# A change to a kernel

A Trainium2 kernel in raw Bass. Each change is traced through the code before it is run; then its result is given, and at the end why.

## The inputs

From the reference program:

~~~python
D_MODEL = 2048
BATCH = 1
SEQ = 256
DEPTH = 1
CHUNK = 64
Q_BLOCK = 128
MLA_HEADS = 16
QK_NOPE = 128
QK_ROPE = 64
V_HEAD = D_MODEL // MLA_HEADS
Q_LORA = 512
KV_LORA = 256
ROPE_THETA = 10000.0
CONV_CH = 1024
CONV_WIDTH = 31
MEM_LEN = 256
MEM_HEADS = 4
MEM_HEAD_DIM = D_MODEL // MEM_HEADS
D_FF = ((-(-8 * D_MODEL // 3)) + 255) // 256 * 256
N_IN = Q_LORA + KV_LORA + QK_ROPE + 2 * CONV_CH + 2 * D_MODEL
EPS = 1e-6
NEG_INF = -1e30
kernel_name = "hybrid_mla_conformer_gated_block"
_drawn_inputs = setup_inputs
def setup_inputs(seed: int = 0) -> dict:
    key = jax.random.key(seed)
    ks = jax.random.split(key, 32)
    f32 = jnp.float32
    L = DEPTH
    def w(k, shape, fan_in):
        return jax.random.normal(k, shape, f32) * (fan_in ** -0.5)
    def gain(k, shape):
        return 1.0 + 0.02 * jax.random.normal(k, shape, f32)
    def bias(k, shape):
        return 0.02 * jax.random.normal(k, shape, f32)
    x = jax.random.normal(ks[0], (BATCH, SEQ, D_MODEL), f32)
    mem = jax.random.normal(ks[1], (BATCH, MEM_LEN, D_MODEL), f32)
    offset = jax.random.randint(ks[2], (BATCH, 1), 0, 4096, dtype=jnp.int32)
    positions = (offset + jnp.arange(SEQ, dtype=jnp.int32)[None, :]).astype(jnp.int32)
    return {
        "x": x,
        "mem": mem,
        "positions": positions,
        "norm_mix": gain(ks[3], (L, D_MODEL)),
        "w_in": w(ks[4], (L, D_MODEL, N_IN), D_MODEL),
        "b_conv_in": bias(ks[5], (L, 2 * CONV_CH)),
        "norm_cq": gain(ks[6], (L, Q_LORA)),
        "w_uq": w(ks[7], (L, Q_LORA, MLA_HEADS * (QK_NOPE + QK_ROPE)), Q_LORA),
        "norm_ckv": gain(ks[8], (L, KV_LORA)),
        "w_ukv": w(ks[9], (L, KV_LORA, MLA_HEADS * (QK_NOPE + V_HEAD)), KV_LORA),
        "w_dw": w(ks[10], (L, CONV_WIDTH, CONV_CH), CONV_WIDTH),
        "b_dw": bias(ks[11], (L, CONV_CH)),
        "ln_conv_g": gain(ks[12], (L, CONV_CH)),
        "ln_conv_b": bias(ks[13], (L, CONV_CH)),
        "w_pw2": w(ks[14], (L, CONV_CH, D_MODEL), CONV_CH),
        "b_pw2": bias(ks[15], (L, D_MODEL)),
        "w_o": w(ks[16], (L, D_MODEL, D_MODEL), D_MODEL),
        "norm_cross": gain(ks[17], (L, D_MODEL)),
        "norm_mem": gain(ks[18], (L, D_MODEL)),
        "w_q_mem": w(ks[19], (L, D_MODEL, D_MODEL), D_MODEL),
        "w_kv_mem": w(ks[20], (L, D_MODEL, 2 * D_MODEL), D_MODEL),
        "w_o_mem": w(ks[21], (L, D_MODEL, D_MODEL), D_MODEL),
        "norm_ffn": gain(ks[22], (L, D_MODEL)),
        "w_gate": w(ks[23], (L, D_MODEL, D_FF), D_MODEL),
        "w_up": w(ks[24], (L, D_MODEL, D_FF), D_MODEL),
        "w_down": w(ks[25], (L, D_FF, D_MODEL), D_FF),
        "norm_final": gain(ks[26], (D_MODEL,)),
    }
def setup_inputs(seed=0):
    import zlib
    import numpy as np
    out = dict(_drawn_inputs(seed))
    spreads = {}
    factors = {'norm_mix': 6.791,
     'b_conv_in': 7.061,
     'norm_cq': 8.0,
     'norm_ckv': 8.0,
     'b_dw': 3.741,
     'ln_conv_g': 6.968,
     'ln_conv_b': 7.746,
     'b_pw2': 4.701,
     'norm_cross': 8.0,
     'norm_mem': 8.0,
     'norm_ffn': 4.021,
     'norm_final': 2.896}
    for name, (base, spread) in spreads.items():
        noise = np.random.default_rng([zlib.crc32(name.encode()), seed]).standard_normal(out[name].shape)
        drawn = base * np.exp(spread * noise) if base else spread * noise
        out[name] = __import__('jax').numpy.asarray(drawn.astype(out[name].dtype))
    for name, factor in factors.items():
        out[name] = (out[name] * factor).astype(out[name].dtype)
    return out
~~~

## The kernel

This version passes the check below. Parts that the changes do not touch are left out, as marked.

~~~python
import math
from contextlib import ExitStack
import numpy as np
import concourse.bass as bass
from concourse import mybir
F32 = mybir.dt.float32
F32R = mybir.dt.float32r
I32 = mybir.dt.int32
ACT = mybir.ActivationFunctionType
ALU = mybir.AluOpType
AX = mybir.AxisListType
ds = bass.ds
P = 128
TOK = 256
NB = TOK // P
D = 2048
DK = D // P
CH = 512
Q_LORA, KV_LORA, ROPE, NOPE, VH = 512, 256, 64, 128, 128
# ... lines 20 to 27 left out
MEM_SCALE = float(D // MEM_HEADS) ** -0.5
# ... lines 29 to 32 left out
TW = 1024
# ... lines 34 to 36 left out
COL_G = COL_U + 2 * CONV_CH
T_A, T_B, T_C = 0, 16, 48
T_E, T_D, T_F = 144, 208, 224
T_G, T_H, T_I, T_J = 256, 288, 320, 496
# ... lines 41 to 48 stand in the diff
VECS = [("norm_mix", 16), ("norm_cross", 16), ("norm_mem", 16), ("norm_ffn", 16),
        ("b_conv_in", 16), ("norm_cq", 4), ("norm_ckv", 2), ("b_dw", 8), ("ln_conv_g", 8), ("ln_conv_b", 8)]
ROW, _n = {}, 0
for _name, _rows in VECS:
# ... lines 53 to 55 left out
def program(nc, x, memT, positions, vecs, w_in, w_uq, w_ukv, w_dwT, w_pw2, b_pw2, w_o, w_q_mem, w_kv_mem,
# ... lines 57 to 64 left out
    with ctx:
        def sb(stack, name, shape, dt=F32):
            return stack.enter_context(nc.sbuf_tensor(name, shape, dt))
        def sem(name):
            return ctx.enter_context(nc.semaphore(name))
# ... lines 70 to 77 left out
        row_bc = sb(row_age, "row_bc", [P, D])
# ... lines 79 to 87 left out
        turns = sb(ctx, "turns", [P, 2, NB, 32])
# ... lines 89 to 102 left out
        xs = sb(ctx, "xs", [P, NB, D])
# ... lines 104 to 113 left out
        gates = sb(early, "gates", [P, NB, 2 * D])
# ... lines 115 to 135 left out
        crossT = [sb(later, f"crossT{j}", [P, DK, TOK], F32R) for j in range(2)]
        middle = ExitStack()
        oT = [sb(middle, f"oT{j}", [P, DK, TOK], F32R) for j in range(2)]
        memV = sb(middle, "memV", [P, NB, D])
# ... lines 140 to 144 left out
        x_f = [sb(middle, "x_f", [P, 4, TOK])[:, :, :], row_bc[:, 0:4 * TOK].rearrange("p (k t) -> p k t", t=TOK)]
# ... lines 146 to 167 left out
        turned = sem("turned")
# ... lines 169 to 202 left out
        m_scores, m_max0, m_max, m_exp, m_inv = (sem(n) for n in
            ("m_scores", "m_max0", "m_max", "m_exp", "m_inv"))
        m_norm, m_turned, m_out, m_pv, o_hi, o_done = (sem(n) for n in
            ("m_norm", "m_turned", "m_out", "m_pv", "o_hi", "o_done"))
        key_hi, key_lo, val_hi, val_lo, m_out_hi = (sem(n) for n in
            ("key_hi", "key_lo", "val_hi", "val_lo", "m_out_hi"))
        x_new, x_turned, x_gained, x_hi_out, x_lo_out = (sem(n) for n in
            ("x_new", "x_turned", "x_gained", "x_hi_out", "x_lo_out"))
        silu_done, act_turned, act_hi_out, act_lo_out = (sem(n) for n in
            ("silu_done", "act_turned", "act_hi_out", "act_lo_out"))
        x_done = sem("x_done")
        table_loaded = sem("table_loaded")
# ... lines 215 to 217 left out
        def vcol(name, k):
            return vecT[:, ds(k + ROW[name], 1)] if not isinstance(k, int) else \
                vecT[:, ROW[name] + k:ROW[name] + k + 1]
        def cols(start, n):
            return slice(start, start + n) if isinstance(start, int) else ds(start, n)
# ... lines 223 to 230 left out
        def _(sp):
            def tile(base, t, src, kt, n, ahead=0):
# ... lines 233 to 235 left out
                dst = raw[:, s, 0:kt * n].rearrange("p (k n) -> p k n", k=kt)
                sp.dma_start(dst, src).then_inc(raw_full[s], 16)
            def x_piece(lo, hi, done):
                sp.dma_start(xs[:, :, lo:hi], x_v[:, :, lo:hi]).then_inc(done, 16)
# ... lines 240 to 265 left out
            for n_chunks, col0, first in ((3, D, T_E), (4, 0, T_E + 24)):
# ... lines 267 to 270 left out
            for t in range(8):
                tile(T_E + 56, t, wkv_v[:, 2 * t:2 * t + 2, D + 3 * CH:2 * D], 2, CH)
            for w_v, n_chunks, n_tiles, first in ((wpw_v, 4, 4, T_D), (wo_v, 4, 8, T_F),
                                                  (wq_v, 4, 8, T_G), (wom_v, 4, 8, T_H)):
# ... lines 275 to 288 left out
            for b in range(NB):
                for c, ready, n in ((2, y_right, 1), (0, y_left, 1), (3, y_right, 2)):
                    at = slice(c * CH, (c + 1) * CH)
                    sp.wait_ge(ready, 2 * b + n)
                    sp.dma_start(out_v[:, b, at], xs[:, b, at]).then_inc(y_out, 16)
            sp.wait_ge(y_out, 128)
        @block.tensor
        def _(pe):
# ... lines 297 to 318 left out
            def turn_group(q, bank, blocks):
# ... lines 320 to 323 left out
                ins.then_inc(turned, 1)
            def turn_stage(q, fills):
                pe.wait_ge(stage_full, fills)
                for g in range(2):
                    turn_group(q, g, [stage[:, b, (2 * g + k) * P:(2 * g + k + 1) * P]
                                      for k in range(2) for b in range(NB)])
            def operand_ready(q):
                pe.wait_ge(turned_out[0], q + 1)
                pe.wait_ge(turned_out[1], q + 1)
# ... lines 333 to 479 left out
            def kv_products(base, chunk):
                pe.wait_ge(lo_done, base + 12)
                pe.wait_ge(acc_free[0], chunk)
                for h in range(2):
                    o = acc[:, 0, h * TOK:(h + 1) * TOK]
                    at = slice(h * (NOPE + VH), h * (NOPE + VH) + NOPE)
# ... lines 486 to 566 left out
            def pointwise(c, first):
                for t in range(4):
# ... lines 569 to 571 left out
                    if t == 2 and not first:
                        turn_stage(c + (Q_D - 1), 2 * c + 2 * S_D)
            pointwise(0, True)
            with pe.Fori(1, 4) as c:
                pointwise(c, False)
# ... lines 577 to 587 stand in the diff
                products(T_F, t, 8, mixT, 2 * t, 2, CH, C_F)
                if t == 2:
                    turn_stage(Q_D + 3, 2 * (S_D + 4))
            with pe.Fori(1, 4) as c:
                x_update(c, T_F, C_F, mixT)
            def mem_queries(h):
                turn_stage(Q_G + h - 2, 2 * (S_G + h + 1))
            def mem_scores(h):
                if h < 2:
                    pe.wait_ge(mq_lo, h + 1)
                else:
                    operand_ready(Q_G + h - 2)
# ... lines 600 to 619 left out
            def mem_values(h):
# ... lines 621 to 624 left out
                for g, bank in enumerate((ov, xt)):
                    for m in range(2):
                        for kb in range(2):
                            o = bank[:, m * TOK:(m + 1) * TOK]
                            at = slice((2 * g + m) * P, (2 * g + m + 1) * P)
                            mm(o, val_h[1][:, kb, at], probs_mT[0][:, kb, :], start=kb == 0, stop=False)
                            mm(o, val_h[0][:, kb, at], probs_mT[1][:, kb, :], start=False, stop=False)
# ... lines 632 to 641 stand in the diff
                    if c == 3 and t == 0:
                        mem_queries(2)
                    if c > 1 and t == 1:
                        mem_scores(c - 2)
# ... lines 646 to 653 left out
            for t in range(8):
                if t % 2 == 0:
                    pe.wait_ge(o_done, t + 2)
                products(T_H, t, 8, oT, 2 * t, 2, CH, C_H)
# ... lines 658 to 663 left out
                    mem_probs_turn(3)
                if t == 4:
                    mem_values(3)
# ... lines 667 to 676 stand in the diff
                for t in range(8):
                    products(i * 16 + T_I, t, 8, crossT, 2 * t, 2, CH, 2 * i + C_I)
                for t in range(8):
                    products(i * 16 + (T_I + 8), t, 8, crossT, 2 * t, 2, CH, 2 * i + (C_I + 1))
# ... lines 681 to 687 left out
            def last_tiles(base):
                for b, half in ((0, None), (1, 0), (1, 1)):
                    n = CH if half is None else CH // 2
                    o = acc[:, b, :] if half is None else tp[:, half, 0:n]
                    for t in range(20, 24):
# ... lines 693 to 696 left out
                        for k in range(kt):
                            hi, lo = (actT[j][:, k0 + k, b * P:(b + 1) * P] for j in range(2))
                            at = k * CH + (half or 0) * n
                            whi, wlo = w_hi[:, s, at:at + n], w_lo[:, s, at:at + n]
# ... lines 701 to 716 left out
        def _(act):
# ... lines 718 to 729 left out
            def turned_hi_part(g, count, dst, gain=None, scale=1.0):
                act.wait_ge(turned, count)
                if gain is None:
                    fn(dst[0].rearrange("p k t -> p (k t)"), tp[:, g, :], ACT.Copy, scale=scale)\
                        .then_inc(turned_hi, 1)
                else:
                    for k in range(2):
                        ins = fn(dst[k], tp[:, g, k * TOK:(k + 1) * TOK], ACT.Copy, scale=gain[k])
                    ins.then_inc(turned_hi, 1)
            def sum_squares(n, norm, b, c, src, scale=None):
# ... lines 740 to 742 left out
                fn(junk[:, 0:src.shape[-1]], src, ACT.Square,
                   accum_out=sq[:, norm, b, cols(c, 1)], **kw).then_inc(square_sum, 1)
# ... lines 745 to 756 left out
            def x_hi(g, name, count):
                turned_hi_part(g % 2, count, [mixT[0][:, 2 * g + k, :] for k in range(2)],
                               gain=[vcol(name, 2 * g + k) for k in range(2)])
# ... lines 760 to 786 left out
            for t in range(8):
# ... lines 788 to 791 left out
                if t == 2:
                    for g in range(2):
                        turned_hi_part(g, 2 * Q_CQ + g + 1, [cqT[0][:, 2 * g + k, :] for k in range(2)],
                                       gain=[vcol("norm_cq", 2 * g + k) for k in range(2)])
                if t == 7:
                    act.wait_ge(turned, 2 * Q_CQ + 2)
# ... lines 798 to 806 left out
            def sigmoid_turned(c, q):
                for g in range(2):
                    act.wait_ge(turned, 2 * q + g + 1)
# ... lines 810 to 814 left out
            for c in range(4):
                for t in range(8):
                    if t == 7:
                        if c == 0:
                            act.wait_ge(turned, 2 * Q_CKV + 2)
# ... lines 820 to 829 left out
                    if c == 0 and t == 5:
                        turned_hi_part(0, 2 * Q_CKV + 1, [ckvT[0][:, k, :] for k in range(2)],
                                       gain=[vcol("norm_ckv", k) for k in range(2)])
                    if c == 0 and t == 5:
                        act.wait_ge(turned, 2 * Q_CKV + 2)
# ... lines 835 to 848 left out
            def queries_out(p, q, first):
                act.wait_ge(turned, 2 * q + 1)
# ... lines 851 to 853 left out
                act.wait_ge(turned, 2 * q + 2)
                fn(qrT[:, :], tp[:, 1, 0:TOK], ACT.Copy).then_inc(turned_out[1], 1)
            def rotary_out(p, q, first):
                if not first:
                    act.wait_ge(scores_ready, 2 * p)
                for b in range(NB):
                    act.wait_ge(turned, 2 * q + (b + 1))
# ... lines 861 to 883 left out
            def operand_hi(g):
                dst, k0 = mem_rows(g)
# ... lines 886 to 888 left out
            def gate_and_pair(i, nth, parity=0, last=False):
                first = nth == 0
                for t in range(12):
# ... lines 892 to 908 left out
                    if t == 10:
# ... lines 910 to 913 left out
                        for b, dst in enumerate((knT[:, :, :].rearrange("p h t -> p (h t)"),
                                                 v_pair[parity][:, :, :, :].rearrange("p b h d -> p (b h d)"))):
                            acc_full(b, i * 3 + (C_C + 2), i * 12 + (T_C + 12))
                            fn(dst, acc[:, b, :], ACT.Copy).then_inc(kv_ready, 1)
# ... lines 918 to 939 left out
            def to_stage(chunk, last_tile, fills, read, before, norm):
                act.wait_ge(read, before)
                for b in range(NB):
                    acc_full(b, chunk, last_tile)
                    fn(stage[:, b, :], acc[:, b, :], ACT.Copy, scale=rfac[:, norm, b:b + 1]).then_inc(stage_full, 1)
                    act.wait_ge(stage_full, fills + (b + 1))
                    act.sem_inc(acc_free[b], 1)
            def keys_out(c, chunk, last_tile):
                for b in range(NB):
                    acc_full(b, chunk, last_tile)
                    fn(xs[:, b, cols(c * CH, CH)], acc[:, b, :], ACT.Copy, scale=rfac[:, R_MEM, b:b + 1])\
# ... lines 951 to 953 left out
            def values_out(c, chunk, last_tile):
                for b in range(NB):
                    acc_full(b, chunk, last_tile)
                    fn(memV[:, b, cols(c * CH, CH)], acc[:, b, :], ACT.Copy, scale=rfac[:, R_MEM, b:b + 1])\
# ... lines 958 to 984 left out
            for t in range(8):
# ... lines 986 to 990 left out
                if t == 5:
                    for j in range(CT):
# ... lines 993 to 995 left out
                        ins = fn(conv[:, j, :], bank[:, (j % 2) * TOK:(j % 2 + 1) * TOK], ACT.Silu,
                                 scale=vcol("ln_conv_g", j), bias=vcol("ln_conv_b", j)).then_inc(silu_ready, 1)
# ... lines 998 to 1009 left out
            def merged_hi(c, q, count):
                for g in range(2):
                    turned_hi_part(g, count + (g + 1), [mixT[0][:, cols(c * 4 + 2 * g, 2), :]], scale=0.5)
            def pointwise(c, first):
                for t in range(4):
                    split_hi(c * 4 + T_D, t + 4)
                    if t == 2 and not first:
                        merged_hi(c - 1, None, 2 * c + (2 * Q_D - 2))
# ... lines 1018 to 1028 stand in the diff
                    sum_squares(z + b, norm, b, c, stage[:, b, :])
            def x_part_hi(c, done, gain):
                act.wait_ge(x_turned, done + 1)
                for k in range(4):
                    ins = fn(x_f[done % 2][:, k, :], x_f[done % 2][:, k, :], ACT.Copy, scale=vcol(gain, c * 4 + k))
                ins.then_inc(x_gained, 1)
                act.wait_ge(x_gained, done + 1)
                fn(crossT[0][:, cols(c * 4, 4), :], x_f[done % 2], ACT.Copy).then_inc(x_hi_out, 1)
            def x_update(c, tile0, done, s0, z0, norm, gain):
                for t in range(8):
                    split_hi(c * 8 + tile0, t + 4)
                    if t == 6:
                        x_part_hi(c - 1, c + (done - 1), gain)
                    if t == 7:
                        x_squares(c, 2 * c + 2 * s0, 2 * c + z0, norm)
            for t in range(8):
                split_hi(T_F, t + 4)
                if t == 2:
                    merged_hi(3, None, 2 * (Q_D + 3))
                if t == 7:
                    x_squares(0, 2 * S_F, Z_F, R_CROSS)
            for c in range(1, 4):
                x_update(c, T_F, 0, S_F, Z_F, R_CROSS, "norm_cross")
            def mem_queries_hi(h):
                if h > 0:
                    act.wait_ge(m_scores, h)
                if h < 2:
                    act.wait_ge(mq_turned, h + 1)
                    fn(memqT[0][:, :, :], x_f[0], ACT.Copy).then_inc(mq_hi, 1)
                else:
                    for g in range(2):
                        turned_hi_part(g, 2 * (Q_G + h - 2) + (g + 1), [memqT[0][:, 2 * g:2 * g + 2, :]])
# ... lines 1061 to 1083 left out
                if h > 0:
                    act.wait_ge(m_pv, 2 * h)
                fn(val_h[0][:, :, :], memV[:, :, h * CH:(h + 1) * CH], ACT.Copy).then_inc(val_hi, 1)
            for t in range(8):
# ... lines 1088 to 1101 stand in the diff
                        to_stage(c + C_G, c * 8 + (T_G + 8), 2 * c + 2 * S_G,
                                 *((mq_turned, c) if c < 3 else (turned, 2 * (Q_G + 1))), R_CROSS)
                    split_hi(c * 8 + T_G, t + 4)
                    if c == 3 and t == 1:
# ... lines 1106 to 1125 left out
            for t in range(8):
                if t == 0:
                    mem_probs_hi(2)
                split_hi(T_H, t + 4)
# ... lines 1130 to 1136 left out
                if t == 3:
                    mem_probs_hi(3)
                if t == 4:
                    mem_out_hi(3)
# ... lines 1141 to 1147 stand in the diff
                for b in range(NB):
                    acc_full(b, chunk, last_tile)
                    fn(silu_g[:, b, :], acc[:, b, :], ACT.Silu, scale=rfac[:, R_FFN, b:b + 1])\
                        .then_inc(silu_done, 1)
                    act.wait_ge(silu_done, 2 * n + (b + 1))
                    act.sem_inc(acc_free[b], 1)
            def act_hi(n):
                act.wait_ge(act_turned, n + 1)
                fn(actT[0][:, cols(n * 4, 4), :], act_f[:, :, :], ACT.Copy).then_inc(act_hi_out, 1)
# ... lines 1157 to 1167 stand in the diff
                        silu_out(2 * i + C_I, i * 16 + (T_I + 8), i)
                    split_hi(i * 16 + T_I, t + 4)
                    if t == 9:
                        act_hi(i - 1)
            def down(c, first, end):
# ... lines 1173 to 1177 left out
                for b in range(NB) if not end else ():
                    act.wait_ge(x_done, 2 * c + (b + 1))
                    sum_squares(2 * c + (Z_J + b), R_FIN, b, c, xs[:, b, cols(c * CH, CH)], scale=D ** -0.5)
# ... lines 1181 to 1184 left out
            for b in range(NB):
                act.wait_ge(x_done, 7 + b)
                if b == 0:
                    sum_squares(6 + Z_J, R_FIN, 0, 3, xs[:, 0, 3 * CH:], scale=D ** -0.5)
                else:
                    act.wait_ge(square_sum, 7 + Z_J)
                    fn(junk[:, 0:CH // 2], xs[:, 1, 3 * CH:3 * CH + CH // 2], ACT.Square, scale=D ** -0.5,
                       accum_out=sq_half[:, :]).then_inc(square_sum, 1)
                    act.wait_ge(x_done, 9)
                    sum_squares(8 + Z_J, R_FIN, 1, 3, xs[:, 1, 3 * CH + CH // 2:], scale=D ** -0.5)
                act.wait_ge(gained, 3)
                act.wait_ge(r_final, b + 1)
                for c in range(2):
                    at = slice(c * CH, (c + 1) * CH)
                    fn(xs[:, b, at], xs[:, b, at], ACT.Copy, scale=rfac[:, R_FIN, b:b + 1]).then_inc(y_left, 1)
# ... lines 1200 to 1202 left out
        def _(dve):
            V = nc.vector
            def split_lo(base, t, width=TW):
                s = t % RING
                dve.wait_ge(hi_done, base + (t + 1))
                V.tensor_tensor(w_lo[:, s, 0:width], raw[:, s, 0:width], w_hi[:, s, 0:width].bitcast(F32),
                                ALU.subtract).then_inc(lo_done, 1)
# ... lines 1210 to 1214 left out
            def turned_lo_part(g, count, dst, gain=None, scale=1.0):
                dve.wait_ge(turned_hi, count)
                if gain is None:
                    V.scalar_tensor_tensor(out=dst[1][0].rearrange("p k t -> p (k t)"), in0=tp[:, g, :], scalar=scale,
                                           in1=dst[0][0].rearrange("p k t -> p (k t)").bitcast(F32),
                                           op0=ALU.mult, op1=ALU.subtract).then_inc(turned_out[g], 1)
                else:
                    for k in range(2):
                        ins = V.scalar_tensor_tensor(out=dst[1][k], in0=tp[:, g, k * TOK:(k + 1) * TOK],
                                                     scalar=gain[k], in1=dst[0][k].bitcast(F32),
                                                     op0=ALU.mult, op1=ALU.subtract)
                    ins.then_inc(turned_out[g], 1)
            sums = [0]
            def mean_square(norm, n, parts, count):
                dve.wait_ge(square_sum, count)
                if parts > 1:
                    V.tensor_reduce(ssum[:, norm, :], sq[:, norm, :, 0:parts], AX.X, ALU.add).then_inc(sums_step, 1)
                    sums[0] += 1
                    dve.wait_ge(sums_step, sums[0])
                    src = ssum[:, norm, :]
                else:
                    src = sq[:, norm, :, 0:1].rearrange("p b o -> p (b o)")
                V.tensor_scalar(mean_sq[:, norm, :], src, 1.0 / n, EPS, ALU.mult, ALU.add).then_inc(ms_ready, 1)
            dve.wait_ge(vec_in, 16)
            def x_lo(g, name, count):
                turned_lo_part(g % 2, count, [[mixT[j][:, 2 * g + k, :] for k in range(2)] for j in range(2)],
                               gain=[vcol(name, 2 * g + k) for k in range(2)])
            x_lo(0, "norm_mix", 1)
            for done, ready, half in ((hi_head, lo_head, slice(0, CH)), (hi_done, lo_done, slice(CH, TW))):
                dve.wait_ge(done, 1)
                V.tensor_tensor(w_lo[:, 0, half], raw[:, 0, half], w_hi[:, 0, half].bitcast(F32),
                                ALU.subtract).then_inc(ready, 1)
# ... lines 1247 to 1249 left out
            for t in range(16):
# ... lines 1251 to 1264 left out
                if t == 10:
                    for g in range(2):
                        turned_lo_part(g, H_CQ + g + 1, [[cqT[j][:, 2 * g + k, :] for k in range(2)] for j in range(2)],
                                       gain=[vcol("norm_cq", 2 * g + k) for k in range(2)])
# ... lines 1269 to 1301 left out
            for c in range(4):
                for t in range(8):
# ... lines 1304 to 1306 left out
                    if c == 0 and t == 5:
                        turned_lo_part(0, H_CKV + 1, [[ckvT[j][:, k, :] for k in range(2)] for j in range(2)],
                                       gain=[vcol("norm_ckv", k) for k in range(2)])
# ... lines 1310 to 1318 left out
            def taps(j, w0, w1, before, turns=()):
                turns = list(turns)
# ... lines 1321 to 1378 left out
            def operand_lo(g):
                dst, k0 = mem_rows(g)
# ... lines 1381 to 1394 left out
            def gate_and_pair(i, nth, last=False):
                first = nth == 0
                for t in range(12):
# ... lines 1398 to 1420 left out
                    at = share_first if first else share_last if last else share
                    turns = range(*(0, 0) if (last if t > 9 else first) else (turn_next if t > 9 else turn_now).get(t, (0, 0)))
# ... lines 1423 to 1460 left out
            with dve.Fori(2, 4) as c:
                for t in range(8):
                    split_lo(c * 8 + T_E, t + 4)
                    late_taps(c, t)
            for t in range(8):
                split_lo(T_E + 32, t + 4)
# ... lines 1467 to 1481 left out
            for t in range(8):
                split_lo(T_E + 40, t + 4)
                if t in (1, 2):
# ... lines 1485 to 1487 left out
                    for h in range(2):
                        V.tensor_scalar(ln_tok[:, b, h * CH:(h + 1) * CH], banks[b][h], bn2[:, b, 0:1],
                                        rfac[:, R_LN, b:b + 1], ALU.subtract, ALU.mult).then_inc(ln_ready, 1)
                key_turns((14, 16, 16, 16, 18, 20, 22, 24)[t], (16, 16, 16, 18, 20, 22, 24, 26)[t])
            for t in range(8):
                split_lo(T_E + 48, t + 4)
                if t in (1, 3):
                    g = t // 2
                    dve.wait_ge(convT_hi, g + 1)
                    V.tensor_tensor(convT[1][:, 4 * g:4 * g + 4, :], conv[:, 4 * g:4 * g + 4, :],
                                    convT[0][:, 4 * g:4 * g + 4, :].bitcast(F32), ALU.subtract).then_inc(convT_lo, 1)
                key_turns((26, 29, 29, 31, 31, 34, 36, 39)[t], (29, 29, 31, 31, 34, 36, 39, 41)[t])
            for t in range(8):
                split_lo(T_E + 56, t + 4)
                key_turns((41, 43, 46, 48, 51, 53, 56, 58)[t], (43, 46, 48, 51, 53, 56, 58, 60)[t])
            def bias_added(b, c, chunk, last_tile, free):
                if free is not None:
                    dve.wait_ge(turned, free)
                acc_full(b, chunk, last_tile)
                V.tensor_tensor(stage[:, b, :], acc[:, b, :], row_bc[:, cols(c * CH, CH)], ALU.add)\
                    .then_inc(acc_free[b], 1)
            def merge(c, chunk, before):
                for b in range(NB):
                    dve.wait_ge(acc_free[b], chunk + 1)
                    V.scalar_tensor_tensor(out=stage[:, b, :], in0=gates[:, b, cols(c * CH + D, CH)], scalar=1.0,
                                           in1=stage[:, b, :], op0=ALU.add, op1=ALU.mult).then_inc(pw_step, 1)
                for b in range(NB):
                    dve.wait_ge(pw_step, before + (b + 1))
                    V.tensor_tensor(stage[:, b, :], stage[:, b, :], gates[:, b, cols(c * CH, CH)], ALU.add)\
                        .then_inc(stage_full, 1)
            def merged_lo(c, count):
                for g in range(2):
                    turned_lo_part(g, count + (g + 1),
                                   [[mixT[j][:, cols(c * 4 + 2 * g, 2), :]] for j in range(2)], scale=0.5)
            dve.wait_ge(branch_a, PAIRS)
            def pointwise(c, first, free):
                for t in range(4):
# ... lines 1525 to 1528 left out
                    split_lo(c * 4 + T_D, t + 4)
# ... lines 1530 to 1532 left out
                        key_turns(60 + t, 61 + t)
                if not first:
                    merged_lo(c - 1, 2 * c + (H_D - 2))
                merge(c, c + C_D, 2 * c)
# ... lines 1537 to 1559 stand in the diff
                    dve.wait_ge(turned, free)
                if turns is not None:
                    dve.wait_ge(x_turned, turns)
                if copied is not None:
                    dve.wait_ge(x_new, copied)
                    dve.wait_ge(square_sum, squared)
                acc_full(b, chunk, last_tile)
                V.tensor_tensor(stage[:, b, :], acc[:, b, :], xs[:, b, cols(c * CH, CH)], ALU.add)\
                    .then_inc(stage_full, 1)
                dve.wait_ge(stage_full, fills + (b + 1))
                dve.sem_inc(acc_free[b], 1)
            dve.wait_ge(x_back, 64)
            for t in range(8):
                for b in range(NB) if t == 6 else ():
                    new_x(b, 0, C_F, T_F + 8, 2 * S_F, 2 * (Q_D + 4))
                split_lo(T_F, t + 4)
                if t == 2:
                    merged_lo(3, H_D + 6)
            for c in range(1, 4):
                for t in range(8):
                    for b in range(NB) if t == 6 else ():
                        new_x(b, c, c + C_F, c * 8 + (T_F + 8), 2 * c + 2 * S_F, turns=c,
# ... lines 1582 to 1587 stand in the diff
                    dve.wait_ge(x_lo_out, 3)
                    if h > 0:
                        dve.wait_ge(mq_lo, h)
                at = (0, 4, 8, 12, 16, 16, 16, 16, 16) if h == 0 else (0, 4, 8, 10, 13, 16, 16, 16, 16)
                for n in range(at[t], at[t + 1]):
                    i, j = n // 4, n % 4
                    src = stage[32 * i:32 * i + 32, :, :].rearrange("p b (k c) -> p b k c", c=P)
                    dst = x_f[0][32 * j:32 * j + 32, :, :].rearrange("p k (b t) -> p b k t", b=NB)
                    ins = V.transpose(dst[:, :, :, 32 * i:32 * i + 32], src[:, :, :, 32 * j:32 * j + 32])
                if at[t] < 16 and at[t + 1] == 16:
                    ins.then_inc(mq_turned, 1)
            def mem_queries_lo(h):
                if h < 2:
                    dve.wait_ge(mq_hi, h + 1)
                    V.tensor_tensor(memqT[1][:, :, :], x_f[0], memqT[0][:, :, :].bitcast(F32), ALU.subtract)\
                        .then_inc(mq_lo, 1)
                else:
                    dve.wait_ge(m_scores, h)
                    for g in range(2):
                        turned_lo_part(g, 2 * (h - 2) + (H_G + g + 1), [[memqT[j][:, 2 * g:2 * g + 2, :]] for j in range(2)])
# ... lines 1608 to 1622 left out
            def mem_probs_lo(h):
                dve.wait_ge(m_out_hi, h + 1)
                hi, lo = (probs_mT[j][:, :, :].rearrange("p k t -> p (k t)") for j in range(2))
                V.tensor_tensor(lo, sc[:, 1, :], hi.bitcast(F32), ALU.subtract).then_inc(m_out, 1)
            def mem_out_lo(h):
                for g, bank in enumerate((ov, xt)):
                    dve.wait_ge(o_hi, 2 * h + (g + 1))
                    hi, lo = (oT[j][:, h * 4 + 2 * g:h * 4 + 2 * g + 2, :].rearrange("p k t -> p (k t)") for j in range(2))
                    V.tensor_tensor(lo, bank[:, :], hi.bitcast(F32), ALU.subtract).then_inc(o_done, 1)
            def keys_lo(h):
                dve.wait_ge(key_hi, h + 1)
                V.tensor_tensor(key_h[1][:, :, :], memKT[:, h * 4:h * 4 + 4, :], key_h[0][:, :, :].bitcast(F32),
                                ALU.subtract).then_inc(key_lo, 1)
            def values_lo(h):
                dve.wait_ge(val_hi, h + 1)
# ... lines 1638 to 1652 stand in the diff
                    if c == 3 and t == 1:
                        mem_max(1)
                        mem_queries_lo(2)
                    if c == 2 and t == 1:
# ... lines 1657 to 1678 left out
            for t in range(8):
                for b in range(NB) if t == 6 else ():
                    new_x(b, 0, C_H, T_H + 8, 2 * S_H, 2 * (Q_G + 2))
# ... lines 1682 to 1686 left out
                split_lo(T_H, t + 4)
# ... lines 1688 to 1694 left out
                    mem_probs_lo(3)
                if t == 4:
                    mem_out_lo(3)
# ... lines 1698 to 1710 stand in the diff
                                       in1=silu_g[:, b, :], op0=ALU.mult, op1=ALU.mult).then_inc(stage_full, 1)
                dve.wait_ge(stage_full, 2 * n + (2 * S_I + b + 1))
                dve.sem_inc(acc_free[b], 1)
            def act_turn(t, n):
                if t == 0:
                    dve.wait_ge(stage_full, 2 * n + (2 * S_I + 2))
                if t < 8:
                    for i, j in ((2 * t // 4, 2 * t % 4), ((2 * t + 1) // 4, (2 * t + 1) % 4)):
                        src = stage[32 * i:32 * i + 32, :, :].rearrange("p b (k c) -> p b k c", c=P)
                        dst = act_f[32 * j:32 * j + 32, :, :].rearrange("p k (b t) -> p b k t", b=NB)
                        ins = V.transpose(dst[:, :, :, 32 * i:32 * i + 32], src[:, :, :, 32 * j:32 * j + 32])
                    if t == 7:
                        ins.then_inc(act_turned, 1)
                if t == 10:
                    dve.wait_ge(act_hi_out, n + 1)
# ... lines 1726 to 1741 stand in the diff
                        gated_up(b, i, 2 * i + (C_I + 1), i * 16 + (T_I + 16))
                    split_lo(i * 16 + T_I, t + 4)
                    act_turn(t, i - 1)
            def down(c, first, end):
                for t in range(24):
                    for b in range(NB) if t == 22 and not end else ():
                        acc_full(b, c + C_J, c * 24 + (T_J + 24))
                        V.tensor_tensor(xs[:, b, cols(c * CH, CH)], acc[:, b, :], xs[:, b, cols(c * CH, CH)],
# ... lines 1750 to 1752 left out
                    if t + 4 < 24 or not end:
                        split_lo(c * 24 + T_J, t + 4, down_tile((t + 4) % 24)[1] * CH)
# ... lines 1755 to 1769 left out
            def last_rows(b, at, new):
                V.tensor_tensor(xs[:, b, at], new, xs[:, b, at], ALU.add).then_inc(x_done, 1)
# ... lines 1772 to 1800 left out
        def _(gp):
# ... lines 1802 to 1812 left out
            def step(ins):
# ... lines 1814 to 1836 left out
            for part in (c2, c3):
                step(G.tensor_scalar(trig[:, :, :, :], turns[:, :, :, :], part, None, ALU.mult))
                step(G.tensor_tensor(resid[:, :, :, :], resid[:, :, :, :], trig[:, :, :, :], ALU.subtract))
            step(G.tensor_scalar(resid[:, 1, :, :], resid[:, 1, :, :], math.pi / 2, None, ALU.add))
# ... lines 1841 to 1850 left out
            def row_factor(norm):
                gp.wait_ge(ms_ready, norm + 1)
                G.tensor_tensor(rfac[:, norm, :], mean_sq[:, norm, :], minus_half[:, :], ALU.pow).then_inc(r_ready, 1)
            def rope(src, dst, heads, wait, before, done):
# ... lines 1855 to 1863 left out
                G.tensor_tensor(dst[0], a1, b1, ALU.subtract)
                return G.tensor_tensor(dst[1], a2, b2, ALU.add)
            row_factor(R_X)
            row_factor(R_CQ)
            gp.wait_ge(turned, 8)
# ... lines 1869 to 1889 left out
            gp.wait_ge(turned, 2 * Q_CKV + 2)
            def query_rope(p, first):
                gp.wait_ge(q_ready, 2 * p + 2)
                if not first:
                    gp.wait_ge(turned, 2 * p + 2 * Q_C)
# ... lines 1895 to 1908 left out
            gp.dma_start(row_bc[:, :], b_pw2.broadcast_to([P, D])).then_inc(row_in, 16)
            x_again(3)
            def keep_x(c, fills):
                at = gp.snap(c * CH) if not isinstance(c, int) else c * CH
                gp.wait_ge(stage_full, fills)
                G.tensor_copy(xs[:, :, cols(at, CH)], stage[:, :, :]).then_inc(x_new, 1)
            def x_part_lo(c, done):
# ... lines 1916 to 1922 stand in the diff
                    keep_x(c, 2 * c + (2 * first_fill + 2))
                row_factor(norm)
            gp.wait_ge(act_lo_out, D_FF // CH)
            gp.dma_start(row_bc[:, :], norm_final.rearrange("(o n) -> o n", o=1).broadcast_to([P, D]))\
                .then_inc(gain_in, 16)
            gp.wait_ge(gain_in, 16)
            for c in range(3):
                gp.wait_ge(square_sum, Z_J + 2 * c + 2)
                at = slice(c * CH, (c + 1) * CH)
                G.tensor_tensor(xs[:, :, at], xs[:, :, at], row_bc[:, None, at].broadcast_to([P, NB, CH]),
# ... lines 1933 to 1941 left out
def kernel(**inputs):
# ... lines 1943 to 1956 left out
    args.append(nc.dram_tensor("out_0_dram", (1, TOK, D), F32, kind="ExternalOutput").ap())
# ... lines 1958 to 1960 left out
~~~

## The check

Each version is built for the chip and then run in the instruction-level simulator with its race detector on. The run must end, and the outputs must be finite and agree with the reference within bounds. A version can fail by a data race, a semaphore race, a deadlock, NaN or inf, wrong values, a read of memory that it has not written, or a refusal by the build. The simulator fills memory that was never written with NaN and refuses most reads of bytes that still belong to an earlier tile.

## Change 1, to the kernel above

~~~diff
--- before.py
+++ after.py
@@ -41,8 +41,8 @@
 T_END = 592
 C_A, C_B, C_C, C_E, C_D, C_F, C_G, C_H, C_I, C_J = 0, 2, 6, 30, 38, 42, 46, 50, 54, 76
 Q_X, Q_CQ, Q_CKV, Q_B, Q_C, Q_LAST = 0, 4, 5, 6, 7, 14
-Q_D, Q_F, Q_G, Q_H = 15, 19, 20, 22
-H_X, H_CQ, H_CKV, H_D, H_F, H_G, H_H = 0, 8, 10, 11, 19, 21, 25
+Q_D, Q_G = 15, 19
+H_X, H_CQ, H_CKV, H_D, H_G = 0, 8, 10, 11, 19
 S_A, S_B, S_D, S_F, S_G, S_H, S_I = 0, 2, 6, 10, 14, 18, 22
 Z_X, Z_CQ, Z_CKV, Z_F, Z_H, Z_J = 0, 8, 10, 12, 20, 28
 R_X, R_CQ, R_CKV, R_MEM, R_LN, R_CROSS, R_FFN, R_FIN = range(8)
@@ -577,11 +577,9 @@
             def x_update(c, tile0, chunk0, lhs):
                 for t in range(8):
                     products(c * 8 + tile0, t, 8, lhs, 2 * t, 2, CH, c + chunk0)
-            def x_operand(t, done, q):
-                if t in (0, 2, 4):
+            def x_operand(t, done):
+                if t % 2 == 0:
                     pe.wait_ge(x_lo_out, done + t // 2 + 1)
-                if t == 6:
-                    operand_ready(q)
             for t in range(8):
                 if t % 2 == 0:
                     operand_ready(Q_D + t // 2)
@@ -632,10 +630,8 @@
                             ins = mm(o, val_h[0][:, kb, at], probs_mT[0][:, kb, :], start=False, stop=kb == 1)
                     ins.then_inc(m_pv, 1)
             for t in range(8):
-                x_operand(t, 0, Q_F)
+                x_operand(t, 0)
                 products(T_G, t, 8, crossT, 2 * t, 2, CH, C_G)
-                if t == 1:
-                    turn_stage(Q_F, 2 * (S_F + 4))
             for c in range(1, 4):
                 for t in range(8):
                     products(c * 8 + T_G, t, 8, crossT, 2 * t, 2, CH, c + C_G)
@@ -667,10 +663,8 @@
             with pe.Fori(1, 4) as c:
                 x_update(c, T_H, C_H, oT)
             for t in range(8):
-                x_operand(t, 3, Q_H)
+                x_operand(t, 4)
                 products(T_I, t, 8, crossT, 2 * t, 2, CH, C_I)
-                if t == 1:
-                    turn_stage(Q_H, 2 * (S_H + 4))
             for t in range(8):
                 products(T_I + 8, t, 8, crossT, 2 * t, 2, CH, C_I + 1)
             with pe.Fori(1, D_FF // CH) as i:
@@ -1018,11 +1012,6 @@
             pointwise(0, True)
             with act.Fori(1, 4) as c:
                 pointwise(c, False)
-            def new_x_hi(c, dst, gain, count):
-                for g in range(2):
-                    turned_hi_part(g, count + (g + 1), [dst[0][:, cols(c * 4 + (2 * g + k), 1), :]
-                                                       .rearrange("p o t -> p (o t)") for k in range(2)],
-                                   gain=[vcol(gain, c * 4 + (2 * g + k)) for k in range(2)])
             def x_squares(c, fills, z, norm):
                 for b in range(NB):
                     act.wait_ge(stage_full, fills + (b + 1))
@@ -1088,14 +1077,15 @@
                 if t == 7:
                     act.wait_ge(x_new, 4)
                     act.wait_ge(r_ready, R_CROSS + 1)
-                    to_stage(C_G, T_G + 8, 2 * S_G, turned, 2 * (Q_F + 1), R_CROSS)
+                    to_stage(C_G, T_G + 8, 2 * S_G, x_turned, 4, R_CROSS)
                 split_hi(T_G, t + 4)
-                if t == 5:
+                if t == 2:
+                    x_part_hi(3, 3, "norm_cross")
+                if t == 6:
+                    act.wait_ge(x_lo_out, 4)
                     keys_hi(0)
-                if t == 6:
+                if t == 7:
                     values_hi(0)
-                if t == 1:
-                    new_x_hi(3, crossT, "norm_cross", 2 * Q_F)
             for c in range(1, 4):
                 for t in range(8):
                     if t == 7:
@@ -1141,7 +1131,7 @@
                 if t == 7:
                     x_squares(0, 2 * S_H, Z_H, R_FFN)
             for c in range(1, 4):
-                x_update(c, T_H, 3, S_H, Z_H, R_FFN, "norm_ffn")
+                x_update(c, T_H, 4, S_H, Z_H, R_FFN, "norm_ffn")
             def silu_out(chunk, last_tile, n):
                 if not (isinstance(n, int) and n == 0):
                     act.wait_ge(stage_full, 2 * n + 2 * S_I)
@@ -1157,11 +1147,13 @@
             for t in range(16):
                 if t == 7:
                     act.wait_ge(r_ready, R_FFN + 1)
+                    act.wait_ge(x_lo_out, 8)
                     silu_out(C_I, T_I + 8, 0)
                 split_hi(T_I, t + 4)
                 if t == 1:
-                    new_x_hi(3, crossT, "norm_ffn", 2 * Q_H)
                     load_table(ACT.Silu)
+                if t == 2:
+                    x_part_hi(3, 7, "norm_ffn")
             with act.Fori(1, D_FF // CH) as i:
                 for t in range(16):
                     if t == 7:
@@ -1537,23 +1529,23 @@
             pointwise(0, True, None)
             with dve.Fori(1, 4) as c:
                 pointwise(c, False, 2 * c + 2 * Q_D)
-            def new_x_lo(c, gain, count):
-                for g in range(2):
-                    turned_lo_part(g, count + (g + 1),
-                                   [[crossT[j][:, cols(c * 4 + (2 * g + k), 1), :].rearrange("p o t -> p (o t)")
-                                     for k in range(2)] for j in range(2)],
-                                   gain=[vcol(gain, c * 4 + (2 * g + k)) for k in range(2)])
-            def x_turn(t, done, fills):
+            def last_x_lo(done):
+                dve.wait_ge(x_hi_out, done + 1)
+                V.tensor_tensor(crossT[1][:, 12:16, :], x_f[done % 2], crossT[0][:, 12:16, :].bitcast(F32),
+                                ALU.subtract).then_inc(x_lo_out, 1)
+            def last_x_turn(step, done, fills):
+                x_turn(step, done, fills, at=(0, 6, 11, 16))
+            def x_turn(t, done, fills, at=(0, 3, 6, 9, 12, 14, 16, 16, 16)):
                 if t == 0:
                     dve.wait_ge(stage_full, fills)
                     if done >= 2:
                         dve.wait_ge(x_lo_out, done - 1)
-                for n in range((0, 3, 6, 9, 12, 14, 16, 16)[t], (3, 6, 9, 12, 14, 16, 16, 16)[t]):
+                for n in range(at[t], at[t + 1]):
                     i, j = n // 4, n % 4
                     src = stage[32 * i:32 * i + 32, :, :].rearrange("p b (k c) -> p b k c", c=P)
                     dst = x_f[done % 2][32 * j:32 * j + 32, :, :].rearrange("p k (b t) -> p b k t", b=NB)
                     ins = V.transpose(dst[:, :, :, 32 * i:32 * i + 32], src[:, :, :, 32 * j:32 * j + 32])
-                if t == 5:
+                if at[t] < 16 and at[t + 1] == 16:
                     ins.then_inc(x_turned, 1)
             def new_x(b, c, chunk, last_tile, fills, free=None, turns=None, copied=None, squared=None):
                 if free is not None:
@@ -1582,6 +1574,8 @@
                               copied=c, squared=2 * c + Z_F)
                     split_lo(c * 8 + T_F, t + 4)
                     x_turn(t, c - 1, 2 * c + 2 * S_F)
+                    if c == 3 and t > 5:
+                        last_x_turn(t - 6, 3, 2 * S_F + 8)
             def mem_query_turns(t, h):
                 if t == 0:
                     dve.wait_ge(stage_full, 2 * (S_G + h + 1))
@@ -1638,15 +1632,16 @@
                 V.tensor_tensor(val_h[1][:, :, :], memV[:, :, h * CH:(h + 1) * CH], val_h[0][:, :, :].bitcast(F32),
                                 ALU.subtract).then_inc(val_lo, 1)
             for t in range(8):
+                split_lo(T_G, t + 4)
                 if t == 0:
+                    last_x_turn(2, 3, 2 * S_F + 8)
+                if t == 1:
                     mean_square(R_CROSS, D, 4, Z_F + 8)
-                split_lo(T_G, t + 4)
-                if t == 5:
+                    last_x_lo(3)
+                if t == 6:
                     keys_lo(0)
-                if t == 6:
+                if t == 7:
                     values_lo(0)
-                if t == 1:
-                    new_x_lo(3, "norm_cross", H_F)
             for c in range(1, 4):
                 for t in range(8):
                     split_lo(c * 8 + T_G, t + 4)
@@ -1698,13 +1693,15 @@
             for c in range(1, 4):
                 for t in range(8):
                     for b in range(NB) if t == 6 else ():
-                        new_x(b, c, c + C_H, c * 8 + (T_H + 8), 2 * c + 2 * S_H, turns=c + 3,
+                        new_x(b, c, c + C_H, c * 8 + (T_H + 8), 2 * c + 2 * S_H, turns=c + 4,
                               copied=c + 4, squared=2 * c + Z_H)
                     split_lo(c * 8 + T_H, t + 4)
-                    x_turn(t, c + 2, 2 * c + 2 * S_H)
+                    x_turn(t, c + 3, 2 * c + 2 * S_H)
+                    if c == 3 and t > 5:
+                        last_x_turn(t - 6, 7, 2 * S_H + 8)
             def gated_up(b, n, chunk, last_tile):
                 if isinstance(n, int) and n == 0:
-                    dve.wait_ge(turned, 2 * (Q_H + 1))
+                    dve.wait_ge(x_turned, 8)
                 dve.wait_ge(silu_done, 2 * n + (b + 1))
                 acc_full(b, chunk, last_tile)
                 V.scalar_tensor_tensor(out=stage[:, b, :], in0=acc[:, b, :], scalar=rfac[:, R_FFN, b:b + 1],
@@ -1726,16 +1723,17 @@
                     V.tensor_tensor(actT[1][:, cols(n * 4, 4), :], act_f[:, :, :],
                                     actT[0][:, cols(n * 4, 4), :].bitcast(F32), ALU.subtract).then_inc(act_lo_out, 1)
             for t in range(16):
-                if t == 0:
-                    mean_square(R_FFN, D, 4, Z_H + 8)
                 if t == 14:
                     dve.wait_ge(x_new, 8)
                     dve.wait_ge(r_ready, R_FFN + 1)
                 for b in range(NB) if t == 14 else ():
                     gated_up(b, 0, C_I + 1, T_I + 16)
                 split_lo(T_I, t + 4)
+                if t == 0:
+                    last_x_turn(2, 7, 2 * S_H + 8)
                 if t == 1:
-                    new_x_lo(3, "norm_ffn", H_H)
+                    mean_square(R_FFN, D, 4, Z_H + 8)
+                    last_x_lo(7)
             with dve.Fori(1, D_FF // CH) as i:
                 for t in range(16):
                     for b in range(NB) if t == 14 else ():
@@ -1916,7 +1914,7 @@
                 gp.wait_ge(x_hi_out, done + 1)
                 hi, lo = (crossT[j][:, cols(c * 4, 4), :] for j in range(2))
                 G.tensor_tensor(lo, x_f[done % 2], hi.bitcast(F32), ALU.subtract).then_inc(x_lo_out, 1)
-            for first_fill, norm, done in ((S_F, R_CROSS, 0), (S_H, R_FFN, 3)):
+            for first_fill, norm, done in ((S_F, R_CROSS, 0), (S_H, R_FFN, 4)):
                 keep_x(0, 2 * first_fill + 2)
                 for c in range(1, 4):
                     x_part_lo(c - 1, c + (done - 1))
~~~

### Trace

1. Hunks in the diff's order.
 - Constants: Q_F, Q_H, H_F, H_H go; Q_G becomes 19, H_G becomes 19.
 - PE: `x_operand` waits on `x_lo_out` at t = 0, 2, 4, 6, without `operand_ready`; both `turn_stage` calls go (bank `tp`, semaphore `turned`).
 - ACT: `new_x_hi` goes; `x_part_hi(3, 3)` and `x_part_hi(3, 7)` arrive; `to_stage` waits for `x_turned` 4; keys and values move to t = 6 and 7; waits on `x_lo_out` 4 and 8 are added; the second phase starts at `done` 4.
 - DVE: `new_x_lo` goes; `last_x_turn` (`stage` to `x_f[1]`, `x_turned`) and `last_x_lo` (writes `crossT[1][:, 12:16]`, increments `x_lo_out`) arrive; `mean_square` moves; the `x_turned` numbers shift by one.
 - GpSimd: the second phase's `done` base goes from 3 to 4.

2. Do the turn counts stay consistent? `Q_D` is 15 and the four merged chunks use q 15 to 18, so `turned` stands at 38 and the next q is 19 = `Q_G`. `H_D` is 11 with two each for four chunks, giving 19 = `H_G`. The old Q_F turn is gone from PE, ACT and DVE together. `mem_queries(2)` and `(3)` take q 19 and 20, and `new_x` for T_H waits for `2 * (Q_G + 2)` = 42. The counts close.

3. Does the parametrised `x_turn` increment once per part? With the default tuple, t = 4 does 12 to 14 and t = 5 does 14 to 16, so the increment comes at t = 5; at t = 6 `at[6] < 16` is false, and `at[8]` exists for t = 7. `last_x_turn` does 0–6, 6–11, 11–16 with the increment at step 2. After T_F parts 0, 1, 2 and the last give `x_turned` 1 to 4; the second phase gives 5 to 8. `turns=c + 4` for c = 1..3 then waits for 5, 6, 7, of which c = 3 waits for 7: parts 4, 5, 6. It closes.

4. Is `stage` kept long enough for the late transposes? At T_F, c = 3, t = 6 `new_x` fills it, and `last_x_turn(0, 3, 2 * S_F + 8)` waits on `stage_full`. The next writer is ACT `to_stage(..., x_turned, 4, ...)`, after `act.wait_ge(x_new, 4)` for the GpSimd copy; ACT's own squares waits come earlier through `square_sum`, which `mean_square` reads. In the second phase the next `stage` writer is `gated_up` on DVE itself, behind `x_turned` 8 and `x_new` 8. No overwrite shows.

5. Are the `x_f` buffers reused safely? done = 3 writes `x_f[1]`, which done = 1 used, after `dve.wait_ge(x_lo_out, 2)`. done = 4 writes `x_f[0]` after `x_lo_out` 3, and memory queries 0 and 1 in between are closed by the DVE's own `mq_lo`. done = 5 waits for 4, 6 for 5, 7 for 6. These are sound as long as a count of n means that parts 0 to n-1 are finished; that depends on who increments.

6. Can the new order deadlock? ACT at T_G t = 2 waits for `x_turned` 4, made by DVE at t = 0 after `split_lo(T_G, 4)`, which needs only ACT's t = 0 split. DVE at t = 1 waits for `x_hi_out` 4, made by ACT at t = 2. ACT's splits up to t = 2 need at most the PE's early tiles, whose operands are parts 0 and 1. PE at t = 6 waits for 4, made by DVE at t = 1. DVE `keys_lo(0)` at t = 6 and `values_lo(0)` at t = 7 meet ACT's t = 6 and t = 7. No cycle appears; `split_hi`'s body is left out.

7. Operands: `last_x_lo` subtracts `crossT[0][:, 12:16, :]`, bitcast to F32, from `x_f[1]`, [128, 4, 256] on each, all SBUF, all starting at partition 0. ACT's `x_part_hi` writes the high part with `.then_inc(x_hi_out, 1)`, and DVE waits for `done + 1`. Legal and written first.

8. Now `x_lo_out`. Formerly only GpSimd incremented it. Now parts 0, 1, 2 come from `G.tensor_tensor(...).then_inc(x_lo_out, 1)` and part 3 from DVE's `last_x_lo(3)`. Is GpSimd's third increment ordered before the DVE's?

9. What DVE has waited for before `last_x_lo(3)`:
 - `last_x_turn(0, 3, ...)`: `x_lo_out` at 2, since done - 1 = 2.
 - `new_x` with c = 3: `x_new` 3, which is `keep_x(2)`. GpSimd's order is `keep_x(2)`, `x_part_lo(2, 2)`, `keep_x(3)`, so this stops one instruction short.
 - `mean_square(R_CROSS, ...)`: `square_sum`, from ACT.
 - `x_hi_out` 4, from ACT's `x_part_hi(3, 3)`, which waits for `x_turned` 4 and its own `x_gained`. It waits for nothing from GpSimd. Its neighbour `split_hi(T_G, 6)` could at most bring in PE tile T_G + 2 (four slots held, as `last_tiles` needs), and PE has then passed only `x_lo_out` 2.
 The DVE's wait for `x_lo_out` 3 in `mem_query_turns` comes later. ACT's `wait_ge(x_lo_out, 4)` at t = 6 and `x_new` 4 at t = 7 are later too.

10. So from `x_lo_out` = 2 the next increment may be GpSimd's part 2 or DVE's part 3, in either order. PE at T_G t = 4 executes `pe.wait_ge(x_lo_out, done + t // 2 + 1)` with value 3. Two different increments can satisfy it. If DVE's comes first, PE reads `crossT[1]` rows 8 and 9 for tile 4 while GpSimd may still be writing rows 8 to 11. The Trainium skill's overview says that the engines have separate instruction streams and synchronise only through semaphores, so being earlier in time is no ordering.

11. Does a neighbouring wait save it? PE's t = 6 wait for 4 needs all four increments and is sound, but follows the t = 4 read. ACT's wait for 4 then orders phase two after all four.

12. Phase two repeats the pattern: GpSimd makes 5, 6, 7 and DVE `last_x_lo(7)` makes 8, having waited only for `x_lo_out` 6 and `x_new` 7, which is again `keep_x(2)`. PE's `x_operand(4, 4)` waits for 7 and is ambiguous likewise. ACT's wait for 8 before `silu_out` is sound.

13. Weighing: counts, buffers and progress hold. The fault met first is the shared `x_lo_out`, whose third and fourth increments come from unordered engines while PE waits for 3. In simulated time GpSimd probably finishes part 2 first, so values would be right, and an actual overlap on `crossT[1]` is only possible. The missing ordering is present on every schedule, which points to a semaphore race as the first report.

Verdict before the run: it fails with a semaphore race (chance of passing: 17 in 100).

### Result

The version failed with a semaphore race.

~~~text
SemaphoreRace: DVE (I-10984) increments semaphore 204:x_lo_out from 3 to 4 and is not ordered after PE (I-4278)'s wait for it >= 3, which can be met by Pool (I-11994) (incremented it to 3) and also by this update: on hardware the wait may pass after either.
~~~

## Trying a fix

Steps 8 to 10 and 12 found it: DVE's 3-to-4 increment of `x_lo_out` is unordered after Pool's 2-to-3, which PE's wait for 3 counts. `last_x_lo` must first wait for `done`; placed there, one line also covers values 7 and 8.

~~~diff
--- before.py
+++ after.py
@@ -1532,4 +1532,5 @@
             def last_x_lo(done):
                 dve.wait_ge(x_hi_out, done + 1)
+                dve.wait_ge(x_lo_out, done)
                 V.tensor_tensor(crossT[1][:, 12:16, :], x_f[done % 2], crossT[0][:, 12:16, :].bitcast(F32),
                                 ALU.subtract).then_inc(x_lo_out, 1)
~~~

DVE's increments to 4 and 8 now follow the Pool increments to 3 and 7 that PE counts, so an early pass is excluded. Pool issues `x_part_lo(2, ...)` before its last `keep_x` and needs only `x_hi_out` 3 or 7, which ACT makes a phase earlier, so no cycle appears. Pool's increment to 5 follows ACT's wait for 4. The remaining risk is a second fault in the moved work or in left-out lines, such as buffer aliasing. Chance of passing: 85 in 100.

The patched version passed the check.

The pass confirms that the order supplied by `dve.wait_ge(x_lo_out, done)` is enough and that it closes no cycle; the patched version was not run on a chip. The patch cures the fault. DVE's last subtraction can no longer overlap GpSimd's part 2 or part 6, while the move of the last part to DVE stays. The helper serves both phases, so the printed code shows no further place to mend; neither phase was tested alone.

## Why change 1 failed

The rule is in the message, "the wait may pass after either": an increment that a wait does not count, but that could otherwise meet it too, must be ordered after the wait or after the increments that it counts. Before the change, only GpSimd's `.then_inc(x_lo_out, 1)` is printed, and PE met part 3 through `operand_ready(q)`.

A chip could be harmed (not run): were DVE first, PE could read `crossT[1]` rows 8 and 9 before GpSimd wrote them.

The trace in hindsight. The verdict before the run was right. Step 9 decided it, showing that DVE's waits stop at `x_lo_out` 2 and `keep_x(2)`; step 10 named the exact wait. Step 9's aside "four slots held" and step 6's split counts rested on left-out lines, but the message's "is not ordered after" confirms that no ordering came through PE. Step 13's guess that GpSimd finishes part 2 first is borne out by "incremented it to 3"; its claim about right values stays untested for the failing version. Step 12's second place is covered in the patched version by the same helper, which waits for 7 there. The pass supports steps 2 to 6 on counts, buffers and progress.

To carry over. When a change moves one piece of a counted sequence to another engine but keeps its semaphore, check each intermediate wait: where the new engine's increment could otherwise meet it too, that increment must be ordered after that wait or after the increments that the wait counts, or it needs its own semaphore.
